# A change to a kernel

A Trainium2 kernel in raw Bass. Each change is traced through the code before it is run; then its result is given, and at the end why.

## The inputs

From the reference program:

~~~python
D_MODEL = 1024
BATCH = 1
SEQ = 128
DEPTH = 1
DEC_BATCH = 1
DEC_SEQ = 1024
PAST_LEN = 256
GRID_W = 64
A_HEADS = 4
A_HEAD_DIM = 64
A_WIDTH = A_HEADS * A_HEAD_DIM
CHUNK = 128
POOL_WINDOWS = (2, 4, 8, 16)
POOL_GROUP = 64
B_WIDTH = len(POOL_WINDOWS) * POOL_GROUP
C_HEADS = 8
QK_NOPE = 64
QK_ROPE = 32
V_DIM = 64
Q_LORA = 384
KV_LORA = 256
C_WIDTH = C_HEADS * V_DIM
MIX_WIDTH = A_WIDTH + B_WIDTH + C_WIDTH
ROPE_AXIS = QK_ROPE // 2
ROPE_THETA = 10000.0
Q_BLOCK = 128
ATTN_SCALE = (QK_NOPE + QK_ROPE) ** -0.5
OFF_U = 0
OFF_V = OFF_U + A_WIDTH
OFF_P = OFF_V + A_WIDTH
OFF_CQ = OFF_P + B_WIDTH
OFF_CKV = OFF_CQ + Q_LORA
OFF_KR = OFF_CKV + KV_LORA
PROJ_COLS = OFF_KR + QK_ROPE
N_EXPERTS = 16
EXPERT_FF = 1024
EC_CAPACITY = 2
NORM_EPS = 1e-6
kernel_name = "hybrid_diffusion_ec_mla_step"
_drawn_inputs = setup_inputs
def setup_inputs(seed: int = 0) -> dict:
    key = jax.random.key(seed)
    ks = jax.random.split(key, 26)
    f32 = jnp.float32
    def nrm(k, shape, scale):
        return jax.random.normal(k, shape, f32) * scale
    return {
        "x_prompt": nrm(ks[0], (BATCH, SEQ, D_MODEL), 1.0),
        "x_sample": nrm(ks[1], (DEC_BATCH, DEC_SEQ, D_MODEL), 1.0),
        "cache_ckv": nrm(ks[2], (DEC_BATCH, DEPTH, PAST_LEN, KV_LORA), 1.0),
        "cache_krope": nrm(ks[3], (DEC_BATCH, DEPTH, PAST_LEN, QK_ROPE), 1.0),
        "c": nrm(ks[4], (DEC_BATCH, D_MODEL), 1.0),
        "c_ctx": nrm(ks[5], (D_MODEL,), 1.0),
        "w_ada": nrm(ks[6], (DEPTH, D_MODEL, 6 * D_MODEL), 0.5 * D_MODEL ** -0.5),
        "b_ada": nrm(ks[7], (DEPTH, 6 * D_MODEL), 0.01),
        "norm1_g": 1.0 + nrm(ks[8], (DEPTH, D_MODEL), 0.05),
        "norm2_g": 1.0 + nrm(ks[9], (DEPTH, D_MODEL), 0.05),
        "w_in": nrm(ks[10], (DEPTH, D_MODEL, PROJ_COLS), D_MODEL ** -0.5),
        "w_s": nrm(ks[11], (DEPTH, A_HEADS, CHUNK, CHUNK), CHUNK ** -0.5),
        "b_s": 1.0 + nrm(ks[12], (DEPTH, A_HEADS, CHUNK), 0.1),
        "w_pool": nrm(ks[13], (DEPTH, len(POOL_WINDOWS), POOL_GROUP, POOL_GROUP), POOL_GROUP ** -0.5),
        "pool_scale": 1.0 + nrm(ks[14], (DEPTH, B_WIDTH), 0.1),
        "q_norm_g": 1.0 + nrm(ks[15], (DEPTH, Q_LORA), 0.05),
        "w_qb": nrm(ks[16], (DEPTH, Q_LORA, C_HEADS * (QK_NOPE + QK_ROPE)), Q_LORA ** -0.5),
        "kv_norm_g": 1.0 + nrm(ks[17], (DEPTH, KV_LORA), 0.05),
        "w_kvb": nrm(ks[18], (DEPTH, KV_LORA, C_HEADS * (QK_NOPE + V_DIM)), KV_LORA ** -0.5),
        "w_out": nrm(ks[19], (DEPTH, MIX_WIDTH, D_MODEL), MIX_WIDTH ** -0.5),
        "w_router": nrm(ks[20], (DEPTH, D_MODEL, N_EXPERTS), D_MODEL ** -0.5),
        "w_e1": nrm(ks[21], (DEPTH, N_EXPERTS, D_MODEL, EXPERT_FF), D_MODEL ** -0.5),
        "w_e3": nrm(ks[22], (DEPTH, N_EXPERTS, D_MODEL, EXPERT_FF), D_MODEL ** -0.5),
        "w_e2": nrm(ks[23], (DEPTH, N_EXPERTS, EXPERT_FF, D_MODEL), EXPERT_FF ** -0.5),
        "final_norm_g": 1.0 + nrm(ks[24], (D_MODEL,), 0.05),
    }
def setup_inputs(seed=0):
    import zlib
    import numpy as np
    out = dict(_drawn_inputs(seed))
    spreads = {}
    factors = {'cache_ckv': 8.0,
     'cache_krope': 8.0,
     'b_ada': 4.416,
     'norm2_g': 5.258,
     'b_s': 4.629,
     'pool_scale': 4.017,
     'q_norm_g': 8.0}
    for name, (base, spread) in spreads.items():
        noise = np.random.default_rng([zlib.crc32(name.encode()), seed]).standard_normal(out[name].shape)
        drawn = base * np.exp(spread * noise) if base else spread * noise
        out[name] = __import__('jax').numpy.asarray(drawn.astype(out[name].dtype))
    for name, factor in factors.items():
        out[name] = (out[name] * factor).astype(out[name].dtype)
    return out
~~~

## The kernel

This version passes the check below. Parts that the changes do not touch are left out, as marked.

~~~python
from contextlib import ExitStack
import numpy as np
import concourse.bass as bass
from concourse import mybir
ALU = mybir.AluOpType
ACT = mybir.ActivationFunctionType
F32 = mybir.dt.float32
U32 = mybir.dt.uint32
AX_X = mybir.AxisListType.X
P = 128
D = 1024
KD = D // P
NS, NPR = 1024, 128
T = NS + NPR
NT = T // P
GROUPS = [(0, 512), (512, 512), (1024, 128)]
GTILES = [range(0, 4), range(4, 8), range(8, 9)]
PAST = 256
KEYS = NS + PAST
ALLK = KEYS + NPR
HEADS, NOPE, ROPE, VD = 8, 64, 32, 64
QK = NOPE + ROPE
QL, KVL = 384, 256
SCALE = float(QK) ** -0.5
OFF_V, OFF_P, OFF_CQ, OFF_CKV, OFF_KR, COLS = 256, 512, 768, 1152, 1408, 1440
NE, FF = 16, 1024
CAPS, CAPP = 2 * NS // NE, 2 * NPR // NE
CAP = CAPS + CAPP
EPS = 1e-6
PAD = 8
# ... lines 31 to 36 stand in the diff
    inv = np.zeros((P, 2, FLAT), np.float32)
    for g, w in enumerate((2, 4, 8, 16)):
        left, right = w // 2, w - 1 - w // 2
        for n, at in ((NS, FLAT_AT[0]), (NPR, FLAT_AT[2])):
# ... lines 41 to 53 left out
    q_rope = np.concatenate([np.ones((NOPE, T), np.float32), cos, sin])
    k_rope = np.concatenate([sin, sin, cos, cos])
    return {
        "eye_ones": eye_ones,
# ... lines 58 to 63 stand in the diff
    jobs += [("h", g, k, "DA"[k % 2]) for g in range(3) for k in range(KD)]
    jobs += [("ada", 0, "D"), ("mod", 0, "D")]
# ... lines 66 to 79 left out
    jobs += [("pool", m, g, "A") for m in range(2) for g in range(3)]
    jobs += [("cache_c", "D"), ("cache_r", "D"), ("new", "D")]
# ... lines 82 to 88 stand in the diff
    OUT = [sum(j[-1] == JOBS[n][-1] for j in JOBS[:n + 1]) for n in range(len(JOBS))]
    ctx = ExitStack()
    with ctx:
        def sb(name, shape, dt=F32):
            return ctx.enter_context(nc.sbuf_tensor(name, shape, dt))
        def sem(name):
            return ctx.enter_context(nc.semaphore(name))
        ps = ctx.enter_context(nc.psum_tensor("ps", [P, 8, 512], F32))
        bank = [ps[:, b, :] for b in range(8)]
# ... lines 98 to 100 left out
        creg = sb("creg", [P, 2 * ALLK])
        def view(region, at, *dims):
            n = int(np.prod(dims))
            v = region[:, at:at + n]
            if len(dims) == 2:
                return v.rearrange("p (a b) -> p a b", a=dims[0])
            if len(dims) == 3:
                return v.rearrange("p (a b c) -> p a b c", a=dims[0], b=dims[1])
            return v
# ... lines 110 to 123 left out
        x_again = [view(wreg, 16384 + s * D, D) for s in range(2)]
        x2 = [view(wreg, 18432 + s * D, D) for s in range(2)]
        x2n = [view(wreg, 20480 + s * D, D) for s in range(2)]
# ... lines 127 to 135 left out
        h2T = hT
# ... lines 137 to 140 left out
        mixT = view(mreg, 0, KD, T)
# ... lines 142 to 151 left out
        b_rows = view(creg, 0, 3, 512)
        ckvT = view(creg, 0, 2, ALLK)
        aff = view(creg, 0, T)
# ... lines 155 to 163 stand in the diff
        vT = sb("vT", [P, V_ROWS])
        cond = sb("cond", [P, KD, 32])
        modT = sb("modT", [P, 2, 48])
        gain1 = sb("gain1", [P, 2, KD])
        gain2 = sb("gain2", [P, 2, KD])
        g1_rows = sb("g1_rows", [P, 2, D])
# ... lines 170 to 174 left out
        w_pool_sb = sb("w_pool_sb", [P, 2, P])
        w_r = sb("w_r", [P, KD, NE])
        rt = sb("rt", [P, 2, 512])
# ... lines 178 to 184 stand in the diff
        idx_gp = [sb(f"idx_gp{s}", [P, 1], U32) for s in range(2)]
        idx_s = sb("idx_s", [P, 1], U32)
        idx_sp = sb("idx_sp", [P, 1], U32)
        ss_x, rs_x, rx = stat[:, 0:9], stat[:, 9:18], stat[:, 18:27]
        a_max, a_neg, a_sum, a_rec = (stat[:, 28 + 4 * s:32 + 4 * s] for s in range(4))
        ss2, rs2 = stat[:, 44:46], stat[:, 46:48]
# ... lines 191 to 204 left out
        cond_ok, gain_ok = sem("cond_ok"), sem("gain_ok")
# ... lines 206 to 212 left out
        w_out_in = sem("w_out_in")
        wq_in, wkv_in, wq_ok = sem("wq_in"), sem("wkv_in"), sem("wq_ok")
        proj_mm, q_out, k_out, v_out = sem("proj_mm"), sem("q_out"), sem("k_out"), sem("v_out")
        s_mm, max_ok, neg_ok, exp_ok, rec_ok, norm_ok = (sem(s) for s in (
            "s_mm", "max_ok", "neg_ok", "exp_ok", "rec_ok", "norm_ok"))
        t_mm, t_out, pv_mm, pv_out = (sem(s) for s in ("t_mm", "t_out", "pv_mm", "pv_out"))
        xa_in = [sem(f"xa_in{s}") for s in range(2)]
        x2_st = [sem(f"x2_st{s}") for s in range(2)]
# ... lines 221 to 229 stand in the diff
        idx_ok, sidx_ok = sem("idx_ok"), sem("sidx_ok")
        rows_in = [sem(f"rows_in{s}") for s in range(2)]
        rows_p_in = [sem(f"rows_p_in{s}") for s in range(2)]
        h_mm, silu_ok, hid_ok, y_mm, y_out, tr_mm, tr_out = (sem(s) for s in (
# ... lines 234 to 240 left out
        def evicted(eng, n):
            eng.wait_ge(out_d if JOBS[n][-1] == "D" else out_a, OUT[n])
# ... lines 243 to 249 left out
        def _(sp):
            sp.dma_start(const[:], eye_ones).then_inc(const_in, 16)
# ... lines 252 to 266 left out
            for r in range(3):
                for g in range(4):
                    at = r * 2048 + g * 512
# ... lines 270 to 299 left out
            def head_weights(i):
                sp.dma_start(wq_raw, w_qb[0, :, i * 2 * QK:(i + 1) * 2 * QK].rearrange(
                    "(k p) f -> p k f", p=P)).then_inc(wq_in, 16)
                for k in range(2):
                    for part in range(2):
                        src = w_kvb[0, k * P:(k + 1) * P, i * 2 * P:(i + 1) * 2 * P]
                        src = src.rearrange("p (j c e) -> p j c e", j=2, c=2)[:, :, part, :]
                        sp.dma_start(wkv[:, k, part, :].rearrange("p (j e) -> p j e", j=2), src).then_inc(wkv_in, 16)
            head_weights(0)
            computed(sp, NUM[("pool", 1, 2)])
            sp.dma_start(w_out_sb, w_out[0].rearrange("(k p) f -> p k f", p=P)).then_inc(w_out_in, 16)
            for t in range(2):
                sp.dma_start(x_again[t], tok_rows(x_sample, x_prompt, t)).then_inc(xa_in[t], 16)
            evicted(sp, NUM[("new",)])
            sp.dma_start(new_ckv[0, 0], new_out[:, 0:KVL]).then_inc(new_st, 16)
            sp.dma_start(new_krope[0, 0], new_out[:, KVL:KVL + ROPE]).then_inc(new_st, 16)
            for i in range(1, 4):
# ... lines 317 to 322 stand in the diff
                sp.dma_start(w1[s], w_e1[0, 0, :, s * 512:(s + 1) * 512].rearrange(
                    "(k p) f -> p k f", p=P)).then_inc(w1_in[s], 16)
            for t in range(NT):
                s = t % 2
                sp.wait_ge(x2_ok, t + 1)
                sp.dma_start(x2_dram[t * P:(t + 1) * P, :], x2[s]).then_inc(x2_st[s], 16)
                if t + 2 < NT:
                    sp.dma_start(x_again[s], tok_rows(x_sample, x_prompt, t + 2)).then_inc(xa_in[s], 16)
                sp.wait_ge(x2n_ok, t + 1)
                sp.dma_start(xn_dram[t * P:(t + 1) * P, :], x2n[s]).then_inc(xn_st[s], 16)
            sp.wait_ge(o_mm, 2 * NT)
# ... lines 334 to 336 left out
            for s in range(2):
                sp.wait_ge(x2_st[s], 16 * (5 - s))
                sp.wait_ge(xn_st[s], 16 * (5 - s))
            sp.wait_ge(h2_mm, 2 * NT)
# ... lines 341 to 347 stand in the diff
                    sp.wait_ge(h_mm, e * 16 + 8 * s + 8)
                    sp.dma_start(w1[s], w_e1[0, bass.ds(e + 1, 1), :, s * 512:(s + 1) * 512].rearrange(
# ... lines 350 to 365 left out
        def _(pe):
            def project(n, w_at, m, g):
                g0, gn = GROUPS[g]
# ... lines 369 to 537 left out
            def attend(i, fill):
# ... lines 539 to 547 left out
                def weigh(t, half):
# ... lines 549 to 556 left out
                    for kt in tiles:
                        for j in range(2):
                            src = kt if t < NT - 1 else 0
# ... lines 560 to 586 left out
                    fill(n - 14)
# ... lines 588 to 608 stand in the diff
            with pe.Fori(0, 3) as i:
                attend(i, lambda x: queries(i + 1, x))
                keys_values(i + 1)
            attend(3, lambda x: out_proj(x) if x < 4 else None)
            def h2_turn(t):
# ... lines 614 to 662 stand in the diff
                    pe.wait_ge(rows_p_in[b], half * 16 + 16)
                if not (first and k < 2):
                    pe.wait_ge(tr_out, q - 1)
                o = bank[6 + k % 2]
                pe.transpose(o[:, 0:CAPS], x_rows[b][:, k * P:(k + 1) * P], ident)
                pe.transpose(o[:, CAPS:CAP], x_rows_p[b][0:CAPP, k * P:(k + 1) * P],
                             ident[0:CAPP, 0:CAPP]).then_inc(tr_mm, 1)
            def back(e, k, q):
                if k == 0:
                    pe.wait_ge(y_out, e * 8 + 8)
                pe.wait_ge(tr_out, q - 1)
                o = bank[6 + k % 2]
                pe.transpose(o[:, 0:P], yT[:, k, 0:CAPS], ident)
                pe.transpose(o[0:CAPP, P:2 * P], yT[:, k, CAPS:CAP], ident).then_inc(tr_mm, 1)
            def expert(half, b, first=False, final=False):
                e = half * 2 + b
                for f in range(8):
# ... lines 680 to 683 left out
                    for w, o, freed in ((w1, bank[f % 2], silu_ok), (w3, bank[2 + f % 2], hid_ok)):
                        if not (first and f < 2):
                            pe.wait_ge(freed, e * 8 + f - 1)
                        for k in range(KD):
                            if f == 0 and w is w1 and k in (0, KD - 1):
                                pe.wait_ge(tr_out, e * 16 + (8 if first else 0) - (k == 0))
# ... lines 690 to 694 left out
                for dm in range(8):
                    if not (first and dm < 2):
                        pe.wait_ge(y_out, e * 8 + dm - 1)
                    for f in range(8):
# ... lines 699 to 702 left out
                        mm = pe.matmul(bank[4 + dm % 2][:, 0:CAP], w2[f // 4][:, f % 4, dm * P:(dm + 1) * P],
                                       hidT[:, f, :], start=(f == 0), stop=(f == 7))
# ... lines 705 to 711 stand in the diff
            with pe.Fori(0, NE // 2 - 1) as i2:
# ... lines 713 to 718 left out
        def _(act):
# ... lines 720 to 730 left out
            act.activation(rs_x, rs_x, ACT.Sqrt).then_inc(sqrt_ok, 1)
            squares = 0
            for n, job in enumerate(JOBS):
                kind = job[0]
                o = bank[n % 8]
                if kind in ("ckv", "cq"):
                    g0, gn = GROUPS[job[2]]
                    src = ckvT if kind == "ckv" else cqT
                    at = g0 if job[2] < 2 or kind == "cq" else KEYS
# ... lines 740 to 772 left out
                elif kind == "u":
                    g0, gn = GROUPS[job[2]]
                    a = act.activation(mixT[:, job[1], g0:g0 + gn], o[:, 0:gn], ACT.Gelu_apprx_tanh)
                elif kind == "pool":
                    g0, gn = GROUPS[job[2]]
                    a = act.activation(mixT[:, 2 + job[1], g0:g0 + gn], o[:, 0:gn], ACT.Copy,
                                       scale=vT[:, V_PS + job[1]:V_PS + job[1] + 1])
# ... lines 780 to 786 left out
            def attend(i):
                def turned(n, ch):
# ... lines 789 to 791 left out
                    act.activation(probT[:, 2 * (t % 2) + j, ch * 512:ch * 512 + w], bank[6][:, 0:w],
                                   ACT.Copy).then_inc(t_out, 1)
                for n in range(18):
# ... lines 795 to 803 left out
                    src = ps[:, s:s + 3, :].rearrange("p b f -> p (b f)")[:, 0:w]
                    act.activation(prob[n % 2][:, 0:w], src, ACT.Exp, bias=a_neg[:, n % 4:n % 4 + 1], scale=SCALE,
                                   accum_out=a_sum[:, n % 4:n % 4 + 1]).then_inc(exp_ok, 1)
# ... lines 807 to 811 left out
            with act.Fori(0, 3) as i:
                attend(i)
# ... lines 814 to 839 stand in the diff
                    if not (first and f < 2):
                        act.wait_ge(hid_ok, e * 8 + f - 1)
                    act.activation(silu_h[:, f % 2, :], bank[f % 2][:, 0:CAP], ACT.Silu).then_inc(silu_ok, 1)
                for dm in range(8):
                    act.wait_ge(y_mm, e * 8 + dm + 1)
                    for cnd, (a, z) in enumerate(((0, CAPS), (CAPS, CAP))):
                        ins = act.activation(yT[:, dm, a:z], bank[4 + dm % 2][:, a:z], ACT.Copy,
                                             scale=modT[:, cnd, 40 + dm:41 + dm])
                    ins.then_inc(y_out, 1)
# ... lines 849 to 851 left out
            for t in range(NT + 1):
                if t < NT:
# ... lines 854 to 856 left out
                    act.activation(fin_squares[t % 2], x_fin[t], ACT.Square, accum_out=ss_x[:, t:t + 1]).then_inc(fss_ok, 1)
                if t > 0:
                    act.wait_ge(fvar_ok, t)
                    act.activation(rs_x[:, t - 1:t], rs_x[:, t - 1:t], ACT.Sqrt).then_inc(fsqrt_ok, 1)
        @block.vector
        def _(dve):
# ... lines 863 to 870 left out
            def fold_wq(i):
                dve.wait_ge(wq_in, i * 16 + 16)
                for k in range(3):
# ... lines 874 to 876 left out
                    src = raw[:, :, NOPE:QK].rearrange("p j (b s e) -> p j b s e", b=2, s=2)
# ... lines 878 to 1018 left out
            def highest(i, n):
# ... lines 1020 to 1022 left out
                src = ps[:, s:s + 3, :].rearrange("p b f -> p (b f)")[:, 0:w]
# ... lines 1024 to 1032 left out
            def attend(i, more):
                def weighed(t):
                    dve.wait_ge(pv_mm, i * NT + t + 1)
                    dve.tensor_copy(mreg[:, bass.ds(i * T + 4 * T + t * P, P)], bank[7][:, 0:P]).then_inc(pv_out, 1)
                for n in range(18):
# ... lines 1038 to 1043 left out
                    dve.wait_ge(exp_ok, i * 18 + n + 1)
                    dve.reciprocal(a_rec[:, r:r + 1], a_sum[:, r:r + 1]).then_inc(rec_ok, 1)
                    dve.wait_ge(rec_ok, i * 18 + n + 1)
                    dve.tensor_scalar(prob[n % 2][:, 0:w], prob[n % 2][:, 0:w], a_rec[:, r:r + 1], None,
                                      ALU.mult).then_inc(norm_ok, 1)
# ... lines 1049 to 1057 left out
            keys_values(0)
            with dve.Fori(0, 3) as i:
# ... lines 1060 to 1136 stand in the diff
                    ins = dve.tensor_scalar(xsT[b][:, k, a:z], bank[6 + k % 2][:, a:z], gain2[:, cnd, k:k + 1],
                                            modT[:, cnd, 24 + k:25 + k], ALU.mult, ALU.add)
                ins.then_inc(tr_out, 1)
            def back(e, b, k, q, first=False):
                if k == 0 and not first:
                    dve.wait_ge(added, (e - 1) * 16)
                    dve.wait_ge(added_p, (e - 1) * 16)
# ... lines 1144 to 1152 stand in the diff
                    dve.wait_ge(h_mm, e * 16 + 2 * f + 2)
                    dve.tensor_tensor(hidT[:, f, :], bank[2 + f % 2][:, 0:CAP], silu_h[:, f % 2, :],
                                      ALU.mult).then_inc(hid_ok, 1)
# ... lines 1156 to 1172 left out
            for t in range(NT + 1):
# ... lines 1174 to 1177 left out
                if t > 0:
# ... lines 1179 to 1181 left out
                    dve.scalar_tensor_tensor(out=x_fin[t - 1], in0=x_fin[t - 1], scalar=rx[:, t - 1:t], in1=final_row,
                                             op0=ALU.mult, op1=ALU.mult).then_inc(fin_ok, 1)
        @block.gpsimd
        def _(pool):
            steps = [0]
            def then(ins):
                steps[0] += 1
                ins.then_inc(pool_step, 1)
# ... lines 1190 to 1193 left out
            for m in range(2):
# ... lines 1195 to 1201 left out
                if m == 1:
                    then(pool.tensor_tensor(a[:, 4:FLAT - 4], b[:, 2:FLAT - 6], b[:, 6:FLAT - 2], ALU.add))
                    then(pool.tensor_tensor(b[64:, 8:FLAT - 8], a[64:, 4:FLAT - 12], a[64:, 12:FLAT - 4], ALU.add))
                then(pool.tensor_tensor(a[0:64, :], a[0:64, :], inv_sb[0:64, m, :], ALU.mult))
                then(pool.tensor_tensor(a[64:, :], b[64:, :], inv_sb[64:, m, :], ALU.mult))
# ... lines 1207 to 1212 stand in the diff
                pool.tensor_copy(idx_g[b][:], pick_s[:, e:e + 1])
                pool.tensor_copy(idx_gp[b][0:CAPP, :], pick_p[0:CAPP, e:e + 1]).then_inc(idx_ok, 1)
# ... lines 1215 to 1221 left out
            def scatter(e, b, ready):
                pool.tensor_copy(idx_s[:], pick_s[:, e:e + 1])
                pool.tensor_copy(idx_sp[0:CAPP, :], pick_p[0:CAPP, e:e + 1]).then_inc(sidx_ok, 1)
                pool.wait_ge(sidx_ok, e + 1)
                pool.wait_ge(tr_out, ready)
                pool.indirect_dma_start(out=x2_dram, out_offset=bass.IndirectOffsetOnAxis(ap=idx_s[:], axis=0),
                                        in_=y_rows[b], in_offset=None, compute_op=ALU.add).then_inc(added, 16)
                pool.indirect_dma_start(out=x2_dram,
                                        out_offset=bass.IndirectOffsetOnAxis(ap=idx_sp[0:CAPP, :], axis=0),
                                        in_=y_rows_p[b][0:CAPP, :], in_offset=None,
# ... lines 1232 to 1238 stand in the diff
            gather(0, 0, later=False)
            gather(1, 1, later=False)
# ... lines 1241 to 1243 left out
                scatter(e, e % 2, min(e * 16 + 24, NE * 16))
Q_BANK = (1, 2, 4, 5, 0, 3)
# ... lines 1246 to 1257 stand in the diff
        'w_e1', 'w_e3', 'w_e2', 'final_norm_g']
_OUTS = [(1, NPR, D), (1, NS, D), (1, 1, NPR, KVL), (1, 1, NPR, ROPE)]
# ... lines 1260 to 1273 left out
~~~

## The check

Each version is built for the chip and then run in the instruction-level simulator with its race detector on. The run must end, and the outputs must be finite and agree with the reference within bounds. A version can fail by a data race, a semaphore race, a deadlock, NaN or inf, wrong values, a read of memory that it has not written, or a refusal by the build. The simulator fills memory that was never written with NaN and refuses most reads of bytes that still belong to an earlier tile.

## Change 1, to the kernel above

~~~diff
--- before.py
+++ after.py
@@ -31,6 +31,8 @@
 FLAT = NS + NPR + 4 * PAD
 FLAT_AT = [PAD, PAD + 512, NS + 3 * PAD]
 RING = 6
+R_TILES = (range(0, 5), range(5, 8), range(8, 9))
+PICKED = T + 1124
 V_N1, V_N2, V_C, V_PS, V_QN, V_KN, V_ROWS = 0, 8, 16, 32, 34, 37, 39
 def tables():
     eye_ones = np.concatenate([np.eye(P), np.ones((P, P))], 1).astype(np.float32)
@@ -58,6 +60,7 @@
         "inv_count": inv.reshape(P, 2 * FLAT),
         "q_rope": q_rope,
         "k_rope": k_rope,
+        "flip": np.ascontiguousarray(np.eye(P, dtype=np.float32)[::-1]),
     }
 def plan_jobs():
     jobs = [("vecs", "D"), ("w_s", "D")]
@@ -82,7 +85,7 @@
     return jobs
 def build(nc, x_prompt, x_sample, cache_ckv, cache_krope, c, c_ctx, w_ada, b_ada, norm1_g, norm2_g,
           w_in, w_s, b_s, w_pool, pool_scale, q_norm_g, w_qb, kv_norm_g, w_kvb, w_out, w_router,
-          w_e1, w_e3, w_e2, final_norm_g, eye_ones, inv_count, q_rope, k_rope,
+          w_e1, w_e3, w_e2, final_norm_g, eye_ones, inv_count, q_rope, k_rope, flip,
           y_prompt, y_sample, new_ckv, new_krope):
     JOBS = plan_jobs()
     NUM = {j[:-1]: n for n, j in enumerate(JOBS)}
@@ -155,9 +158,15 @@
         logit = view(creg, T, NT, NE)
         prob_e = view(creg, T + 144, NT, NE)
         r_stat = view(creg, T + 288, 4, NT)
-        top_val = view(creg, T + 324, CAP)
-        top_idx_f = view(creg, T + 468, CAP)
-        picked = view(creg, T + 612, 4, NE)
+        merge_mask = view(creg, T, CAPS)
+        merge_diff = view(creg, T + 144, CAPS)
+        list_val = view(creg, T + 324, 2 * CAPS)
+        list_idx_f = view(creg, T + 580, 2 * CAPS)
+        top_val = view(creg, T + 836, CAP)
+        top_idx_f = view(creg, T + 980, CAP)
+        picked = view(creg, PICKED, 4, NE)
+        list_turned = view(creg, PICKED + 64, 2 * NE)
+        flip_sb = view(creg, PICKED + 96, P)
         const = sb("const", [P, 2 * P])
         ident, ones = const[:, 0:P], const[:, P:2 * P]
         vecs = sb("vecs", [P, P])
@@ -178,7 +187,7 @@
         mod_rows = rt[:, 0, :]
         w_rot = sb("w_rot", [P, KD, ROPE])
         stat = sb("stat", [P, 48])
-        top_idx = sb("top_idx", [NE, CAP], U32)
+        list_idx = sb("list_idx", [NE, CAPS + CAP], U32)
         pick_s = sb("pick_s", [P, NE], U32)
         pick_p = sb("pick_p", [P, NE], U32)
         idx_g = [sb(f"idx_g{s}", [P, 1], U32) for s in range(2)]
@@ -221,9 +230,11 @@
         xn_st = [sem(f"xn_st{s}") for s in range(2)]
         o_mm, o_out, x2_ok, ss2_ok, var2_ok, sqrt2_ok, rec2_ok, x2n_ok = (sem(s) for s in (
             "o_mm", "o_out", "x2_ok", "ss2_ok", "var2_ok", "sqrt2_ok", "rec2_ok", "x2n_ok"))
-        h2_mm, h2_out_a, h2_out_d, lg_mm, lg_out = (sem(s) for s in (
-            "h2_mm", "h2_out_a", "h2_out_d", "lg_mm", "lg_out"))
-        r_mm, r_step, r_exp = sem("r_mm"), sem("r_step"), sem("r_exp")
+        h2_mm, h2_out, lg_mm, lg_out = (sem(s) for s in ("h2_mm", "h2_out", "lg_mm", "lg_out"))
+        tok_mm, shift_ok, r_exp, prob_ok, back_mm, aff_out = (sem(s) for s in (
+            "tok_mm", "shift_ok", "r_exp", "prob_ok", "back_mm", "aff_out"))
+        flip_in, list_ok, flip_mm, turned_ok, merged, picks_mm, picks_ok, r_step = (sem(s) for s in (
+            "flip_in", "list_ok", "flip_mm", "turned_ok", "merged", "picks_mm", "picks_ok", "r_step"))
         w1_in = [sem(f"w1_in{s}") for s in range(2)]
         w3_in = [sem(f"w3_in{s}") for s in range(2)]
         w2_in = [sem(f"w2_in{s}") for s in range(2)]
@@ -317,6 +328,8 @@
                 sp.wait_ge(wq_ok, i)
                 sp.wait_ge(proj_mm, i * 12)
                 head_weights(i)
+            sp.wait_ge(proj_mm, 48)
+            sp.dma_start(flip_sb, flip).then_inc(flip_in, 16)
             sp.wait_ge(pv_mm, 4 * NT)
             sp.wait_ge(new_st, 32)
             for s in range(2):
@@ -341,7 +354,7 @@
             for s in range(2):
                 sp.dma_start(w2[s], w_e2[0, 0, s * 512:(s + 1) * 512, :].rearrange(
                     "(k p) f -> p k f", p=P)).then_inc(w2_in[s], 16)
-            sp.wait_ge(lg_mm, 3)
+            sp.wait_ge(lg_mm, NT)
             sp.dma_start(final_row, final_norm_g.rearrange("(a d) -> a d", a=1).to_broadcast([P, D])).then_inc(frow_in, 16)
             with sp.Fori(0, NE - 1) as e:
                 for s in range(2):
@@ -588,21 +601,25 @@
                 weigh(8, 0)
                 fill(4)
                 fill(5)
-            def out_proj(x):
+            def out_proj(x, ks=range(KD)):
                 t, hf = divmod(x, 2)
-                if x == 0:
-                    pe.wait_ge(w_out_in, 16)
-                    evicted(pe, NUM[("pool", 1, 2)])
-                if hf == 0:
-                    pe.wait_ge(pv_out, 3 * NT + t + 1)
-                if x >= 4:
-                    pe.wait_ge(o_out, x - 3)
-                elif x >= 2:
-                    pe.wait_ge(exp_ok, 69 + x)
-                for k in range(KD):
-                    mm = pe.matmul(bank[O_BANK[x % 4]], mixT[:, k, t * P:(t + 1) * P],
+                if ks[0] == 0:
+                    if x == 0:
+                        pe.wait_ge(w_out_in, 16)
+                        evicted(pe, NUM[("pool", 1, 2)])
+                    if hf == 0:
+                        pe.wait_ge(pv_out, 3 * NT + t + 1)
+                    if x >= 6:
+                        pe.wait_ge(o_out, x - 1)
+                    elif x >= 4:
+                        pe.wait_ge(o_out, x - 3)
+                    elif x >= 2:
+                        pe.wait_ge(exp_ok, 69 + x)
+                for k in ks:
+                    mm = pe.matmul(bank[o_bank(x)], mixT[:, k, t * P:(t + 1) * P],
                                    w_out_sb[:, k, hf * 512:(hf + 1) * 512], start=(k == 0), stop=(k == KD - 1))
-                mm.then_inc(o_mm, 1)
+                if k == KD - 1:
+                    mm.then_inc(o_mm, 1)
             for x in range(6):
                 queries(0, x)
             keys_values(0)
@@ -614,49 +631,85 @@
                 pe.wait_ge(x2n_ok, t + 1)
                 for hf in range(2):
                     if t >= 1:
-                        pe.wait_ge(h2_out_d if hf else h2_out_a, t)
+                        pe.wait_ge(h2_out, 2 * t - 1 + hf)
                     for a in range(4):
                         kk = 4 * hf + a
                         mm = pe.transpose(bank[4 + hf][:, a * P:(a + 1) * P], x2n[t % 2][:, kk * P:(kk + 1) * P], ident)
                     mm.then_inc(h2_mm, 1)
-            def logits(g):
-                g0, gn = GROUPS[g]
-                pe.wait_ge(h2_out_a, GTILES[g][-1] + 1)
-                pe.wait_ge(h2_out_d, GTILES[g][-1] + 1)
-                if g:
-                    pe.wait_ge(lg_out, g)
-                else:
+            def logits(t):
+                pe.wait_ge(h2_out, 2 * t + 2)
+                if t == 0:
                     pe.wait_ge(w_r_in, 16)
                     pe.wait_ge(t_out, 4 * 50)
+                else:
+                    pe.wait_ge(lg_out, t)
                 for k in range(KD):
-                    mm = pe.matmul(bank[6][0:NE, 0:gn], w_r[:, k, :], h2T[:, k, g0:g0 + gn],
-                                   start=(k == 0), stop=(k == KD - 1))
+                    mm = pe.matmul(bank[6][0:NE, 0:P], w_r[:, k, :],
+                                   h2T[:, k, t * P:(t + 1) * P], start=(k == 0), stop=(k == KD - 1))
                 mm.then_inc(lg_mm, 1)
-            for t in range(2, NT):
+            def by_token(g):
+                pe.wait_ge(lg_out, R_TILES[g][-1] + 1)
+                for t in R_TILES[g]:
+                    mm = pe.transpose(bank[7][:, t * NE:(t + 1) * NE], aff[0:NE, t * P:(t + 1) * P], ident[0:NE, 0:NE])
+                mm.then_inc(tok_mm, 1)
+            def by_expert(g):
+                pe.wait_ge(prob_ok, g + 1)
+                if g:
+                    pe.wait_ge(aff_out, 1)
+                for a, t in enumerate(R_TILES[g]):
+                    o = bank[3] if g == 2 or a == 4 else bank[0]
+                    mm = pe.transpose(o[0:NE, (a % 4) * P:(a % 4 + 1) * P], prob_e[:, t, :], ident)
+                mm.then_inc(back_mm, 1)
+            for t in range(2, 8):
                 out_proj(2 * t)
                 if t == 3:
                     h2_turn(1)
-                out_proj(2 * t + 1)
-                h2_turn(0 if t == 2 else t - 1)
-                if t == 5:
-                    logits(0)
-            h2_turn(NT - 1)
-            logits(1)
-            logits(2)
-            pe.wait_ge(lg_out, 3)
-            for t in range(NT):
-                mm = pe.transpose(bank[7][:, t * NE:(t + 1) * NE], aff[0:NE, t * P:(t + 1) * P], ident[0:NE, 0:NE])
-            mm.then_inc(r_mm, 1)
-            pe.wait_ge(r_step, R_PROB)
-            for t in range(NT):
-                mm = pe.transpose(bank[t // 4][0:NE, (t % 4) * P:(t % 4 + 1) * P], prob_e[:, t, :], ident)
-            mm.then_inc(r_mm, 1)
-            pe.wait_ge(r_step, R_TOP)
+                if t >= 3:
+                    logits(t - 2 if t > 3 else 0)
+                if t == 3:
+                    out_proj(7)
+                    h2_turn(2)
+                    logits(1)
+                elif t == 6:
+                    out_proj(13, range(0, 4))
+                    by_token(0)
+                    out_proj(13, range(4, KD))
+                    h2_turn(5)
+                else:
+                    out_proj(2 * t + 1)
+                    h2_turn(0 if t == 2 else t - 1)
+                if t == 6:
+                    by_expert(0)
+            out_proj(16)
+            logits(6)
+            h2_turn(7)
+            out_proj(17, range(0, 4))
+            logits(7)
+            out_proj(17, range(4, 5))
+            by_token(1)
+            out_proj(17, range(5, KD))
+            by_expert(1)
+            h2_turn(8)
+            logits(8)
+            by_token(2)
+            by_expert(2)
+            pe.wait_ge(list_ok, 1)
+            pe.wait_ge(aff_out, 3)
+            for a, x in enumerate((list_val, list_idx_f)):
+                mm = pe.transpose(bank[3][:, P + a * NE:P + (a + 1) * NE], x[0:NE, 0:CAPS], ident[0:NE, 0:NE])
+            mm.then_inc(flip_mm, 1)
+            pe.wait_ge(flip_in, 16)
+            pe.wait_ge(turned_ok, 1)
+            for a in range(2):
+                mm = pe.matmul(bank[3][0:NE, (2 + a) * P:(3 + a) * P], list_turned[:, a * NE:(a + 1) * NE], flip_sb,
+                               start=True, stop=True)
+            mm.then_inc(flip_mm, 1)
+            pe.wait_ge(merged, 1)
             pe.transpose(bank[4][:, 0:NE], top_val[0:NE, 0:CAPS], ident[0:NE, 0:NE])
             pe.transpose(bank[4][:, NE:2 * NE], top_idx_f[0:NE, 0:CAPS], ident[0:NE, 0:NE])
             pe.transpose(bank[4][0:CAPP, 2 * NE:3 * NE], top_val[0:NE, CAPS:CAP], ident[0:NE, 0:NE])
             pe.transpose(bank[4][0:CAPP, 3 * NE:4 * NE], top_idx_f[0:NE, CAPS:CAP],
-                         ident[0:NE, 0:NE]).then_inc(r_mm, 1)
+                         ident[0:NE, 0:NE]).then_inc(picks_mm, 1)
             def gathered(half, b, k, q, first=False):
                 if k == 0:
                     pe.wait_ge(rows_in[b], half * 16 + 16)
@@ -705,7 +758,7 @@
                     mm.then_inc(y_mm, 1)
                     if not final:
                         gathered(half + b, 1 - b, dm, e * 16 + 8 + dm)
-            pe.wait_ge(r_step, R_PICK)
+            pe.wait_ge(picks_ok, 1)
             for k in range(KD):
                 gathered(0, 0, k, k, first=True)
             expert(0, 0, first=True)
@@ -814,26 +867,42 @@
                 keys_out(i + 1)
             attend(3)
             def h2_evict(t):
-                act.wait_ge(h2_mm, 2 * t + 1)
                 cnd = t // 8
-                for a in range(4):
-                    ins = act.activation(h2T[:, a, t * P:(t + 1) * P], bank[4][:, a * P:(a + 1) * P], ACT.Identity,
-                                         bias=modT[:, cnd, 24 + a:25 + a], scale=gain2[:, cnd, a:a + 1])
-                ins.then_inc(h2_out_a, 1)
+                for hf in range(2):
+                    act.wait_ge(h2_mm, 2 * t + 1 + hf)
+                    for a in range(4):
+                        kk = 4 * hf + a
+                        ins = act.activation(h2T[:, kk, t * P:(t + 1) * P], bank[4 + hf][:, a * P:(a + 1) * P],
+                                             ACT.Identity, bias=modT[:, cnd, 24 + kk:25 + kk],
+                                             scale=gain2[:, cnd, kk:kk + 1])
+                    ins.then_inc(h2_out, 1)
+            def router_exp(g):
+                a, z = R_TILES[g][0], R_TILES[g][-1] + 1
+                act.wait_ge(shift_ok, g + 1)
+                act.activation(prob_e[:, a:z, :], logit[:, a:z, :], ACT.Exp).then_inc(r_exp, 1)
             act.wait_ge(gain_ok, 2)
             for t in range(NT):
+                s = t % 2
+                if t == 6:
+                    router_exp(0)
+                if t == 3:
+                    h2_evict(0)
+                    h2_evict(1)
+                elif t > 3:
+                    h2_evict(t - 1)
+                if t == 8:
+                    router_exp(1)
                 act.wait_ge(x2_ok, t + 1)
                 if t >= 2:
-                    act.wait_ge(xn_st[t % 2], 16 * (t // 2))
+                    act.wait_ge(xn_st[s], 16 * (t // 2))
                     act.wait_ge(h2_mm, 2 * (t - 1))
-                act.activation(x2n[t % 2], x2[t % 2], ACT.Square, accum_out=ss2[:, t % 2:t % 2 + 1]).then_inc(ss2_ok, 1)
+                act.activation(x2n[s], x2[s], ACT.Square, accum_out=ss2[:, s:s + 1]).then_inc(ss2_ok, 1)
                 act.wait_ge(var2_ok, t + 1)
-                act.activation(rs2[:, t % 2:t % 2 + 1], ss2[:, t % 2:t % 2 + 1], ACT.Sqrt).then_inc(sqrt2_ok, 1)
-                if t >= 1:
-                    h2_evict(t - 1)
-            h2_evict(NT - 1)
-            act.wait_ge(r_step, R_SHIFT)
-            act.activation(prob_e, logit, ACT.Exp).then_inc(r_exp, 1)
+                act.activation(rs2[:, s:s + 1], ss2[:, s:s + 1], ACT.Sqrt).then_inc(sqrt2_ok, 1)
+                act.wait_ge(rec2_ok, t + 1)
+                act.activation(x2n[s], x2[s], ACT.Copy, scale=rs2[:, s:s + 1]).then_inc(x2n_ok, 1)
+            h2_evict(8)
+            router_exp(2)
             def expert(e, first=False):
                 for f in range(8):
                     act.wait_ge(h_mm, e * 16 + 2 * f + 1)
@@ -1060,77 +1129,132 @@
                 attend(i, True)
                 keys_values(i + 1)
             attend(3, False)
-            def h2_evict(t):
-                dve.wait_ge(h2_mm, 2 * t + 2)
-                cnd = t // 8
-                for a in range(4):
-                    kk = 4 + a
-                    ins = dve.tensor_scalar(h2T[:, kk, t * P:(t + 1) * P], bank[5][:, a * P:(a + 1) * P],
-                                            gain2[:, cnd, kk:kk + 1], modT[:, cnd, 24 + kk:25 + kk], ALU.mult, ALU.add)
-                ins.then_inc(h2_out_d, 1)
-            def logits_out(g):
-                g0, gn = GROUPS[g]
-                dve.wait_ge(lg_mm, g + 1)
-                dve.tensor_copy(aff[0:NE, g0:g0 + gn], bank[6][0:NE, 0:gn]).then_inc(lg_out, 1)
-            dve.wait_ge(gain_ok, 2)
-            for t in range(NT):
-                s, cnd = t % 2, t // 8
-                if t >= 2:
+            def o_evict(x):
+                t, hf = divmod(x, 2)
+                s = t % 2
+                if hf == 0 and t >= 2:
                     dve.wait_ge(x2_st[s], 16 * (t // 2))
-                    dve.wait_ge(ss2_ok, t - 1)
-                for hf in range(2):
-                    x = 2 * t + hf
-                    dve.wait_ge(o_mm, x + 1)
-                    dve.tensor_tensor(x2[s][:, hf * 512:(hf + 1) * 512], bank[O_BANK[x % 4]],
-                                      g1_rows[:, cnd, hf * 512:(hf + 1) * 512], ALU.mult).then_inc(o_out, 1)
-                dve.wait_ge(o_out, 2 * t + 2)
-                dve.wait_ge(xa_in[s], 16 * (t // 2 + 1))
-                dve.tensor_tensor(x2[s], x2[s], x_again[s], ALU.add).then_inc(x2_ok, 1)
+                    dve.wait_ge(x2n_ok, t - 1)
+                dve.wait_ge(o_mm, x + 1)
+                dve.tensor_tensor(x2[s][:, hf * 512:(hf + 1) * 512], bank[o_bank(x)],
+                                  g1_rows[:, t // 8, hf * 512:(hf + 1) * 512], ALU.mult).then_inc(o_out, 1)
+            def norm2(t):
+                s = t % 2
                 dve.wait_ge(ss2_ok, t + 1)
                 dve.tensor_scalar(ss2[:, s:s + 1], ss2[:, s:s + 1], 1.0 / D, EPS, ALU.mult, ALU.add).then_inc(var2_ok, 1)
                 dve.wait_ge(sqrt2_ok, t + 1)
                 dve.reciprocal(rs2[:, s:s + 1], rs2[:, s:s + 1]).then_inc(rec2_ok, 1)
-                dve.wait_ge(rec2_ok, t + 1)
-                dve.tensor_scalar(x2n[s], x2[s], rs2[:, s:s + 1], None, ALU.mult).then_inc(x2n_ok, 1)
-                if t >= 1:
-                    h2_evict(t - 1)
-                if t == 5:
-                    logits_out(0)
-            h2_evict(NT - 1)
-            logits_out(1)
-            logits_out(2)
+            def logits_out(t):
+                dve.wait_ge(lg_mm, t + 1)
+                dve.tensor_copy(aff[0:NE, t * P:(t + 1) * P], bank[6][0:NE, 0:P]).then_inc(lg_out, 1)
             done = [0]
             def routed(ins):
                 done[0] += 1
                 ins.then_inc(r_step, 1)
                 dve.wait_ge(r_step, done[0])
-            dve.wait_ge(r_mm, 1)
-            routed(dve.tensor_copy(logit.rearrange("p t e -> p (t e)"), bank[7][:, 0:NT * NE]))
-            routed(dve.tensor_reduce(r_stat[:, 0, :], logit, AX_X, ALU.max))
-            routed(dve.tensor_tensor(logit, logit, r_stat[:, 0, :].unsqueeze(2).to_broadcast([P, NT, NE]), ALU.subtract))
-            assert done[0] == R_SHIFT
-            dve.wait_ge(r_exp, 1)
-            routed(dve.tensor_reduce(r_stat[:, 1, :], prob_e, AX_X, ALU.add))
-            routed(dve.reciprocal(r_stat[:, 2, :], r_stat[:, 1, :]))
-            routed(dve.tensor_tensor(prob_e, prob_e, r_stat[:, 2, :].unsqueeze(2).to_broadcast([P, NT, NE]), ALU.mult))
-            assert done[0] == R_PROB
-            dve.wait_ge(r_mm, 2)
-            routed(dve.tensor_copy(aff[0:NE, :], ps[0:NE, 0:3, :].rearrange("p b f -> p (b f)")[:, 0:T]))
-            for cnd, (a, z, at, cap) in enumerate(((0, NS, 0, CAPS), (NS, T, CAPS, CAPP))):
-                for r in range(cap // 8):
-                    v = top_val[0:NE, at + 8 * r:at + 8 * r + 8]
+            def shifted(g):
+                a, z = R_TILES[g][0], R_TILES[g][-1] + 1
+                dve.wait_ge(tok_mm, g + 1)
+                routed(dve.tensor_copy(logit[:, a:z, :].rearrange("p t e -> p (t e)"), bank[7][:, a * NE:z * NE]))
+                routed(dve.tensor_reduce(r_stat[:, 0, a:z], logit[:, a:z, :], AX_X, ALU.max))
+                dve.tensor_tensor(logit[:, a:z, :], logit[:, a:z, :],
+                                  r_stat[:, 0, a:z].unsqueeze(2).to_broadcast([P, z - a, NE]),
+                                  ALU.subtract).then_inc(shift_ok, 1)
+            def normalised(g):
+                a, z = R_TILES[g][0], R_TILES[g][-1] + 1
+                dve.wait_ge(r_exp, g + 1)
+                routed(dve.tensor_reduce(r_stat[:, 1, a:z], prob_e[:, a:z, :], AX_X, ALU.add))
+                routed(dve.reciprocal(r_stat[:, 2, a:z], r_stat[:, 1, a:z]))
+                dve.tensor_tensor(prob_e[:, a:z, :], prob_e[:, a:z, :],
+                                  r_stat[:, 2, a:z].unsqueeze(2).to_broadcast([P, z - a, NE]),
+                                  ALU.mult).then_inc(prob_ok, 1)
+            def probs_out(g):
+                a = R_TILES[g][0] * P
+                n = len(R_TILES[g]) * P
+                dve.wait_ge(back_mm, g + 1)
+                first = bank[3] if g == 2 else bank[0]
+                ins = dve.tensor_copy(aff[0:NE, a:a + min(n, 512)], first[0:NE, 0:min(n, 512)])
+                if n > 512:
+                    ins = dve.tensor_copy(aff[0:NE, a + 512:a + n], bank[3][0:NE, 0:n - 512])
+                ins.then_inc(aff_out, 1)
+                dve.wait_ge(aff_out, g + 1)
+            def pick(g, rounds):
+                a, z = R_TILES[g][0] * P, (R_TILES[g][-1] + 1) * P
+                vals = top_val[0:NE, CAPS:CAP] if g == 2 else list_val[0:NE, g * CAPS:(g + 1) * CAPS]
+                cap = CAPP if g == 2 else CAPS
+                for r in rounds:
+                    v = vals[:, 8 * r:8 * r + 8]
+                    at = g * CAPS + 8 * r
                     routed(dve.max(v, aff[0:NE, a:z]))
-                    dve.max_index(top_idx[:, at + 8 * r:at + 8 * r + 8], v, aff[0:NE, a:z])
-                    routed(dve.match_replace(aff[0:NE, a:z], v, aff[0:NE, a:z], -1.0))
-            routed(dve.tensor_copy(top_idx_f[0:NE, :], top_idx[:]))
-            routed(dve.tensor_scalar(top_idx_f[0:NE, CAPS:CAP], top_idx_f[0:NE, CAPS:CAP], float(NS), None, ALU.add))
-            assert done[0] == R_TOP
-            dve.wait_ge(r_mm, 3)
+                    ins = dve.max_index(list_idx[:, at:at + 8], v, aff[0:NE, a:z])
+                    if r < cap // 8 - 1:
+                        ins = dve.match_replace(aff[0:NE, a:z], v, aff[0:NE, a:z], -1.0)
+                    routed(ins)
+            dve.wait_ge(gain_ok, 2)
+            for t in range(6):
+                o_evict(2 * t)
+                if t >= 3:
+                    logits_out(t - 2 if t > 3 else 0)
+                o_evict(2 * t + 1)
+                if t == 3:
+                    logits_out(1)
+                norm2(t)
+            o_evict(12)
+            logits_out(4)
+            shifted(0)
+            normalised(0)
+            o_evict(13)
+            norm2(6)
+            probs_out(0)
+            pick(0, range(0, 2))
+            o_evict(14)
+            logits_out(5)
+            pick(0, range(2, 6))
+            o_evict(15)
+            pick(0, range(6, 7))
+            norm2(7)
+            pick(0, range(7, 8))
+            o_evict(16)
+            logits_out(6)
+            pick(0, range(8, 10))
+            logits_out(7)
+            shifted(1)
+            normalised(1)
+            o_evict(17)
+            probs_out(1)
+            pick(0, range(10, 11))
+            norm2(8)
+            pick(0, range(11, 13))
+            logits_out(8)
+            shifted(2)
+            pick(0, range(13, 14))
+            normalised(2)
+            pick(0, range(14, 16))
+            dve.tensor_copy(list_idx_f[0:NE, 0:CAPS], list_idx[:, 0:CAPS]).then_inc(list_ok, 1)
+            probs_out(2)
+            pick(1, range(0, 8))
+            dve.wait_ge(flip_mm, 1)
+            dve.tensor_copy(list_turned, bank[3][:, P:P + 2 * NE]).then_inc(turned_ok, 1)
+            pick(2, range(0, 2))
+            pick(1, range(8, 16))
+            for out, src, base in ((list_idx_f[0:NE, CAPS:2 * CAPS], list_idx[:, CAPS:2 * CAPS], R_TILES[1][0] * P),
+                                   (top_idx_f[0:NE, CAPS:CAP], list_idx[:, 2 * CAPS:CAPS + CAP], NS)):
+                routed(dve.tensor_copy(out, src))
+                routed(dve.tensor_scalar(out, out, float(base), None, ALU.add))
+            dve.wait_ge(flip_mm, 2)
+            first_v, first_i = bank[3][0:NE, 2 * P:3 * P], bank[3][0:NE, 3 * P:4 * P]
+            last_v, last_i = list_val[0:NE, CAPS:2 * CAPS], list_idx_f[0:NE, CAPS:2 * CAPS]
+            mask, diff = merge_mask[0:NE, :], merge_diff[0:NE, :]
+            dve.tensor_tensor(mask, first_v, last_v, ALU.is_ge)
+            dve.tensor_tensor(top_val[0:NE, 0:CAPS], first_v, last_v, ALU.max)
+            routed(dve.tensor_tensor(diff, first_i, last_i, ALU.subtract))
+            routed(dve.tensor_tensor(diff, diff, mask, ALU.mult))
+            dve.tensor_tensor(top_idx_f[0:NE, 0:CAPS], diff, last_i, ALU.add).then_inc(merged, 1)
+            dve.wait_ge(picks_mm, 1)
             dve.tensor_copy(picked[:, 0, :], bank[4][:, 0:NE])
             dve.tensor_copy(picked[0:CAPP, 2, :], bank[4][0:CAPP, 2 * NE:3 * NE])
             dve.tensor_copy(pick_s[:], bank[4][:, NE:2 * NE])
-            routed(dve.tensor_copy(pick_p[0:CAPP, :], bank[4][0:CAPP, 3 * NE:4 * NE]))
-            assert done[0] == R_PICK
+            dve.tensor_copy(pick_p[0:CAPP, :], bank[4][0:CAPP, 3 * NE:4 * NE]).then_inc(picks_ok, 1)
             def gathered(b, k, q):
                 dve.wait_ge(tr_mm, q + 1)
                 for cnd, (a, z) in enumerate(((0, CAPS), (CAPS, CAP))):
@@ -1144,9 +1268,9 @@
                 dve.wait_ge(tr_mm, q + 1)
                 o = bank[6 + k % 2]
                 dve.tensor_scalar(y_rows[b][:, k * P:(k + 1) * P], o[:, 0:P],
-                                  creg[:, bass.ds(T + 612 + e, 1)], None, ALU.mult)
+                                  creg[:, bass.ds(PICKED + e, 1)], None, ALU.mult)
                 dve.tensor_scalar(y_rows_p[b][0:CAPP, k * P:(k + 1) * P], o[0:CAPP, P:2 * P],
-                                  creg[0:CAPP, bass.ds(T + 612 + 2 * NE + e, 1)], None, ALU.mult).then_inc(tr_out, 1)
+                                  creg[0:CAPP, bass.ds(PICKED + 2 * NE + e, 1)], None, ALU.mult).then_inc(tr_out, 1)
             def expert(e, b, first=False, unscattered=False, final=False):
                 for f in range(8):
                     dve.wait_ge(silu_ok, e * 8 + f + 1)
@@ -1207,6 +1331,10 @@
                 pool.tensor_tensor(a, a, p, ALU.subtract).then_inc(diff_ok, 1)
             computed(pool, NUM[("kr", 2)])
             pool.memset(cache_r, 0.0).then_inc(crope_zero, 1)
+            for t in range(NT):
+                pool.wait_ge(o_out, 2 * t + 2)
+                pool.wait_ge(xa_in[t % 2], 16 * (t // 2 + 1))
+                pool.tensor_tensor(x2[t % 2], x2[t % 2], x_again[t % 2], ALU.add).then_inc(x2_ok, 1)
             def gather(e, b, later=True):
                 if later:
                     pool.wait_ge(h_mm, (e - 2) * 16 + 1)
@@ -1232,7 +1360,7 @@
                                         compute_op=ALU.add).then_inc(added_p, 16)
                 pool.wait_ge(added, (e + 1) * 16)
                 pool.wait_ge(added_p, (e + 1) * 16)
-            pool.wait_ge(r_step, R_PICK)
+            pool.wait_ge(picks_ok, 1)
             for s in range(2):
                 pool.wait_ge(xn_st[s], 16 * (5 - s))
                 pool.wait_ge(x2_st[s], 16 * (5 - s))
@@ -1246,12 +1374,10 @@
 K_GROUPS = ((0, 512), (512, 512), (1024, 384))
 V_BANK, V_TILES = (5, 3, 4), (4, 4, 3)
 CHUNK_TILES = (4, 4, 2)
-O_BANK = (1, 2, 0, 3)
+def o_bank(x):
+    return (1, 2, 0, 3)[x] if x < 4 else 1 + x % 2
 def turns_before(n, ch):
     return 3 * n + ch if n < 16 else 32 + n
-R_SHIFT, R_PROB = 3, 6
-R_TOP = R_PROB + 1 + 2 * (CAP // 8) + 2
-R_PICK = R_TOP + 1
 LAST_SQ = {2 * g + 1: ("sskv", g) for g in range(3)} | {6 + 3 * g + 2: ("ssq", g) for g in range(3)}
 _INS = ['x_prompt', 'x_sample', 'cache_ckv', 'cache_krope', 'c', 'c_ctx', 'w_ada', 'b_ada', 'norm1_g', 'norm2_g',
         'w_in', 'w_s', 'b_s', 'w_pool', 'pool_scale', 'q_norm_g', 'w_qb', 'kv_norm_g', 'w_kvb', 'w_out', 'w_router',
~~~

### Trace

**Step 1. The hunks in order.**
- Constants: R_TILES splits the tiles into 0–4, 5–7 and 8; PICKED = T + 1124.
- Tables and signature: a new input `flip`, the reversed identity.
- creg views: merge_mask, merge_diff, list_val, list_idx_f, moved top_val, top_idx_f and picked, then list_turned and flip_sb. list_idx [16, 272] replaces top_idx.
- Semaphores: h2_out replaces h2_out_a and h2_out_d; r_mm splits into several; picks_ok replaces the R_PICK count.
- SP: flip load after proj_mm 48; final_row waits lg_mm 9.
- PE: out_proj may be split over k, on banks 1 and 2 from x = 4. logits go per tile to bank 6, by_token to bank 7, by_expert to banks 0 and 3, and the flip to bank 3.
- ACT: evicts both h2 halves, runs Exp per group, and scales x2n.
- DVE: o_evict, norm2, per-group routing, picks and a merge.
- Pool: adds x_again into x2 and increments x2_ok.
- o_bank replaces O_BANK.

**Step 2. The creg layout.** T = 1152. list_val is T+324..580, list_idx_f ..836, top_val ..980, top_idx_f ..1124, picked ..1188, list_turned ..1220, flip_sb ..1348. The end is 2500, under 2·1408 = 2816. flip_sb lies over ckvT, whose PE readers are counted by proj_mm: six queries, three key groups and three value groups give 12 per pass, so 48 covers all four. merge_mask covers logit, whose last ACT read is behind r_exp 3. merge_diff covers prob_e, whose last PE read is behind back_mm 3. DVE waits for both before the merge. The views hold.

**Step 3. The merge.** Is the pairing right? The matmul gives out[e, j] = list[e, 127−j], so group 0 comes back ascending and group 1 stays descending. The elementwise maximum of those two is the top 128 of the union. Index bases are 0, 640 and 1024. `ALU.is_ge`, the subtract, the multiply and the add choose the index; each VectorE instruction has at most one PSUM tensor input, as the Trainium skill's PSUM page requires. The arithmetic is right.

**Step 4. out_proj banks.** x = 0..3 use banks 1, 2, 0, 3; x = 4 and 5 use 1 and 2 after o_out 1 and 2; x = 6 uses bank 1 after o_out 5, which is o_evict(4); x = 17 uses bank 2 after o_out 16, which is o_evict(15). The split x = 13 and x = 17 keep start at k = 0 and the increment at k = 7, and the matmuls and transposes in between write other banks (6 and 7). The counts close.

**Step 5. x2 and x2n.** Pool adds after `pool.wait_ge(o_out, 2 * t + 2)` and the xa_in wait, all in SBUF. DVE reuses x2[s] after x2_st[s] and x2n_ok t − 1, so ACT has finished with tile t − 2. ACT writes x2n[s] after xn_st[s] and h2_mm 2(t − 1), so PE has turned tile t − 2. The scaling Copy follows `act.wait_ge(rec2_ok, t + 1)`. These orders stand.

**Step 6. The h2 handshake, first trips.** h2_turn(t) waits h2_out 2t − 1 and 2t, then raises h2_mm to 2t + 2. h2_evict(t) waits h2_mm 2t + 1 and 2t + 2 and adds two to h2_out.
- PE at t = 2: out_proj(4), out_proj(5), h2_turn(0). h2_mm = 2.
- ACT at t = 2 passes `act.wait_ge(h2_mm, 2 * (t - 1))`, which asks for 2.
- ACT at t = 3 starts with h2_evict(0), h2_out = 2, then h2_evict(1).
- PE at t = 3: out_proj(6), then h2_turn(1), which waits h2_out 1 and 2. h2_mm = 4, so h2_evict(1) brings h2_out to 4.
- PE continues: logits(0) needs h2_out 2; out_proj(7); h2_turn(2) needs 3 and 4, and h2_mm = 6; logits(1) needs h2_out 4 and lg_out 1, which logits_out(0) gives.
- DVE: o_evict(6), logits_out(0), o_evict(7), logits_out(1), norm2(3). ACT finishes tile 3. Nothing is stuck yet.

**Step 7. The fourth trip.** Which tile does ACT evict next? The lines are:

`if t == 3:` `h2_evict(0)` `h2_evict(1)` `elif t > 3:` `h2_evict(t - 1)`

At t = 4 the call is h2_evict(3), whose first wait is h2_mm 2·3 + 1 = 7. PE has issued turns 0, 1 and 2, so h2_mm is 6. PE at t = 4 runs out_proj(8), which needs o_out 7 from o_evict(6), already done. Then logits(t − 2) = logits(2) executes `pe.wait_ge(h2_out, 2 * t + 2)`, a wait for 6. h2_out is 4.

Only h2_evict raises h2_out. ACT holds at h2_mm 7; the next raise of h2_mm is in h2_turn(3), which PE issues after logits(2) and out_proj(9). PE holds at h2_out 6; the next raise is behind ACT's wait. Each stands behind the other.

**Step 8. Can another call supply tile 2?** The tiles evicted in the loop are 0 and 1 at t = 3, then 3, 4, 5, 6, 7 at t = 4..8, and after it `h2_evict(8)`. Tile 2 is in no call. DVE's old h2_evict is removed, and the ACT hunk is printed without a gap from h2_evict to expert. The increments total 8·2 = 16, while logits(8) waits for 18, so even another interleaving could not finish. A pull-ahead on TensorE does not help: the Trainium skill's page on the tensor engine says only LDWEIGHTS is advanced and matmuls stay in program order.

**Step 9. The other engines at that point.** DVE at t = 4 performs o_evict(8), since o_mm 9 comes before the stuck wait, then waits lg_mm 3 in logits_out(2). Pool waits o_out 10, SP waits x2_ok 5. None of them raises h2_out or h2_mm, so none breaks the cycle.

**Step 10. Remaining places, briefly.** by_token(0) waits lg_out 5, and DVE reads bank 7 after tok_mm. by_expert(1) reuses bank 0 after aff_out 1, by_expert(2) bank 3 likewise. pick(0) touches aff columns 0..639, while logits_out(5) and later write from 640 on. The flip transposes use bank 3 columns 128 and up, after aff_out 3. list_idx adds 512 bytes per partition. The lines that gather the table inputs are left out, so the passing of `flip` into the build is not shown. These come later than the stuck point or show no fault.

**Step 11. Weighing.** The cycle between ACT's h2_evict(3) and PE's logits(2) holds on every schedule, because both queues keep their order and the counts 6 and 4 are fixed. No race or build refusal was found ahead of it. The forecast is a deadlock at the fourth trip of the norm2 loop.

Verdict before the run: it deadlocks (chance of passing: 3 in 100).

### Result

The version deadlocked.

~~~text
DeadlockException: Deadlock detected!
simulate(): machine quiescent with 17 timeline(s) still parked — deadlock:
  core 0 I-211: parked on SemWait { wait: SyncWait { sync_type: semaphore, id: 179, ant_name: Some("x2_ok"), wait_mode: sem_ge_imm, wait_value: Some(5), wait_reg: None }, receive_overhead_ns: 0 }
  core 0 I-2570: parked on SemWait { wait: SyncWait { sync_type: semaphore, id: 186, ant_name: Some("h2_out"), wait_mode: sem_ge_imm, wait_value: Some(6), wait_reg: None }, receive_overhead_ns: 12 }
  core 0 I-4751: parked on SemWait { wait: SyncWait { sync_type: semaphore, id: 185, ant_name: Some("h2_mm"), wait_mode: sem_ge_imm, wait_value: Some(7), wait_reg: None }, receive_overhead_ns: 8 }
  core 0 I-5858: parked on SemWait { wait: SyncWait { sync_type: semaphore, id: 187, ant_name: Some("lg_mm"), wait_mode: sem_ge_imm, wait_value: Some(3), wait_reg: None }, receive_overhead_ns: 7 }
[cut]
~~~

## Trying a fix

Steps 7 and 8 found it: the message's h2_mm wait for 7 is ACT's h2_evict(3), and its h2_out wait for 6 is PE's logits(2). The repair must evict tile 2 after h2_turn(2); adding it at t = 3 leaves every later call in place.

~~~diff
--- before.py
+++ after.py
@@ -889,5 +889,5 @@
                     h2_evict(0)
                     h2_evict(1)
-                elif t > 3:
+                if t >= 3:
                     h2_evict(t - 1)
                 if t == 8:
~~~

At t = 3 ACT evicts 0, 1 and 2; h2_turn(2) needs only x2n_ok 3 and h2_out 4, both already available. logits(2) then gets h2_out 6, and nine tiles give 18 for logits(8). Tiles 4 and 7 are still evicted before router_exp(0) and router_exp(1), as those need. The remaining risk is a hidden race or value fault in the picks, the creg overlays or left-out lines; the counts recounted close. Chance of passing: 88 in 100.

The patched version passed the check.

The run confirms that tile 2 was the missing eviction and that nothing else in the change fails the check; the patched version was not run on a chip. The patch cures the fault and keeps the whole change. With it, ACT's Square of tile 3 stands behind `h2_turn(2)`. Calling `h2_evict(2)` ahead of `h2_evict(3)` at t = 4 would also supply the count.

## Why change 1 failed

The deciding rule is that a wait cannot pass below its count; it comes from the code and the message. Before the change, ACT and DVE each evicted tile `t - 1` at every t >= 1 and tile 8 after the loop, which left no gap.

A chip would hang too: the Trainium skill's page on debugging hangs names unsatisfiable semaphore waits as a cause, and program order holds for ACT and for matmuls. That is not run.

The trace in hindsight. Step 7 decided it, with Step 8 counting 8·2 = 16 increments against the 18 that `logits(8)` needs; both hold. One count is off: Steps 7 and 11 speak of the fourth trip, but t = 4 is the fifth trip of ACT's loop, which starts at t = 0. Step 2's count of 12 `proj_mm` per pass rests partly on left-out lines, and Step 10 left the passing of `flip` into the build open; the patched version's pass settles both as far as the check reaches. The trace named no second fault, and the run showed none.

To carry over. When a change delays per-tile work and lets one trip catch up several tiles, list every index the producer handles and compare its total increments with the consumer's last wait.
